# A change to a kernel

A Trainium2 kernel in Tile. Each change is traced through the code before it is run; then its result is given, and at the end why.

## The inputs

From the reference program:

~~~python
D_MODEL = 1024
BATCH = 1
SEQ = 256
DEPTH = 2
N_CONV_LAYERS = DEPTH // 2
N_MLA_LAYERS = DEPTH - N_CONV_LAYERS
CONV_WIDTH = 3
V_HEAD_DIM = 128
N_HEADS = D_MODEL // V_HEAD_DIM
QK_NOPE_DIM = 128
QK_ROPE_DIM = 64
KV_LORA_RANK = D_MODEL // 4
Q_LORA_RANK = 3 * D_MODEL // 8
D_FF = -(-8 * D_MODEL // (3 * 256)) * 256
ROPE_THETA = 10000.0
RMS_EPS = 1e-6
Q_BLOCK = 128
DEPTH_2 = 1
CHUNK = 64
LEFT_CHUNKS = 8
A_HEADS = 8
A_HEAD_DIM = 64
A_WIDTH = A_HEADS * A_HEAD_DIM
REL_CLIP = 128
B_HEADS = 4
B_HEAD_DIM = 128
B_WIDTH = B_HEADS * B_HEAD_DIM
CONV_K = 4
PEER_HEADS = 8
N_KEYS = 128
N_EXPERTS = N_KEYS * N_KEYS
PEER_TOPK = 16
D_KEY = 256
PEER_BLOCK = 128
EPS = 1e-6
IN_SIZES = [A_WIDTH, A_WIDTH, A_WIDTH, 2 * B_WIDTH, B_WIDTH, B_WIDTH, B_HEADS, B_HEADS, D_MODEL, D_MODEL]
IN_COLS = sum(IN_SIZES)
_drawn_inputs = setup_inputs
def setup_inputs(seed=0):
    out = dict(first_inputs(seed))
    for name, value in second_inputs(seed + 1).items():
        if name != "x":
            out[name + "_2"] = value
    return out
def setup_inputs(seed=0):
    import zlib
    import numpy as np
    out = dict(_drawn_inputs(seed))
    spreads = {}
    factors = {'conv_ffn_norm_g': 5.12,
     'kv_norm_g': 8.0,
     'kv_latent_norm_g': 8.0,
     'mla_norm_g': 8.0,
     'mla_q_norm_g': 8.0,
     'mla_ffn_norm_g': 5.635,
     'b_ada_2': 3.042,
     'norm1_g_2': 8.0,
     'conv_b_2': 200.0,
     'b_igate_2': 64.0,
     'rel_bias_2': 8.0,
     'mlstm_norm_g_2': 29.341,
     'norm2_g_2': 21.28,
     'final_g_2': 21.281}
    for name, (base, spread) in spreads.items():
        noise = np.random.default_rng([zlib.crc32(name.encode()), seed]).standard_normal(out[name].shape)
        drawn = base * np.exp(spread * noise) if base else spread * noise
        out[name] = __import__('jax').numpy.asarray(drawn.astype(out[name].dtype))
    for name, factor in factors.items():
        out[name] = (out[name] * factor).astype(out[name].dtype)
    return out
~~~

## The kernel

This version passes the check below. Parts that the changes do not touch are left out, as marked.

~~~python
import math
from contextlib import ExitStack, contextmanager
import numpy as np
import concourse.bass as bass
import concourse.tile as tile
from concourse import mybir
from concourse._compat import with_exitstack
F32 = mybir.dt.float32
F32R = mybir.dt.float32r
BF = mybir.dt.bfloat16
I32 = mybir.dt.int32
U32 = mybir.dt.uint32
# ... lines 13 to 16 left out
P = 128
TC = dict(schedule_with_timeline_sim=True)
D = 1024
KD = D // P
T = 256
NT = T // P
# ... lines 23 to 25 left out
ROPE_HALF = 32
NOPE, PE_DIM, VD, HEADS = 128, 64, 128, 8
# ... lines 28 to 30 left out
CH = 2048
HC = 1024
LAG = 5
C_ID, C_TRI, C_TRIU, C_IOTA, C_FREQ, C_PHASE = 0, 128, 256, 384, 512, 576
# ... lines 35 to 45 left out
def bcast_rows(ap, n, offset=0):
    return bass.AP(tensor=ap.tensor, offset=ap.offset + offset, ap=[[0, P], [1, n]])
@with_exitstack
def tile_kernel(ctx, tc, A, out, taps=None):
# ... lines 50 to 52 left out
    persist = ctx.enter_context(tc.tile_pool(name="persist", bufs=1))
    small = ctx.enter_context(tc.tile_pool(name="small", bufs=4))
    xpool = ctx.enter_context(tc.tile_pool(name="xpool", bufs=1))
    strm = ctx.enter_context(tc.tile_pool(name="strm", bufs=3))
# ... lines 57 to 62 left out
    def mmps(side=None):
        if side is None:
            turn[0] += 1
            side = turn[0] % turn[1] == 0
        if side:
            return psum.tile([P, 512], F32, name="mb", tag="mb", bufs=2)
        return psum.tile([P, 512], F32, name="mm", tag="mm", bufs=6)
    def accps():
        return psum.tile([P, 512], F32, name="acc", tag="mm", bufs=6)
    @contextmanager
    def prio(d):
        p = tc.cur_priority
        tc.cur_priority = max(0, p + d)
        try:
            yield
        finally:
            tc.cur_priority = p
    def in_order():
        return tc.manual_schedule(engines={mybir.EngineType.PE})
    cst = persist.tile([P, C_END], F32)
    nc.sync.dma_start(cst, A["consts"])
    ident = cst[:, C_ID:C_ID + P]
    tri = cst[:, C_TRI:C_TRI + P]
    triu = cst[:, C_TRIU:C_TRIU + P]
    iota = cst[:, C_IOTA:C_IOTA + P]
    ones = persist.tile([P, P], F32)
    nc.vector.memset(ones, 1.0)
    minus_half = persist.tile([P, 8], F32)
    nc.vector.memset(minus_half, -0.5)
    def chunk_halves(src, F=CH, side=False, bufs=3):
        pool, sfx = (side, "2") if side else (strm, "")
        raw = pool.tile([P, CH], F32, name="raw" + sfx, tag="raw" + sfx, bufs=3 if side else 2)
        nc.sync.dma_start(raw[:, :F], src)
        for a in range(0, F, HC):
            n = min(HC, F - a)
            hi = pool.tile([P, HC], F32R, name="whi" + sfx, tag="whi" + sfx, bufs=bufs)
            lo = pool.tile([P, HC], F32R, name="wlo" + sfx, tag="wlo" + sfx, bufs=bufs)
            nc.scalar.activation(hi[:, :n], raw[:, a:a + n], AF.Copy)
            nc.vector.tensor_sub(lo[:, :n], raw[:, a:a + n], hi[:, :n])
            yield hi, lo
    def split(hi, lo, src):
        nc.scalar.activation(hi, src, AF.Copy)
        nc.vector.tensor_sub(lo, src, hi)
    def mm(ps, lhsT, rhs, start, stop):
        nc.tensor.matmul(ps, lhsT, rhs, start=start, stop=stop, skip_group_check=True)
    def ws3(ps, W, X, first=True, last=True, late=False):
        n = len(W)
        seq = []
        if late:
            seq += [(W[k][0], X[k][0]) for k in range(n)]
            seq += [(W[k][1], X[k][0]) for k in range(n)]
            seq += [(W[k][0], X[k][1]) for k in range(n)]
        else:
            for k in range(n):
                seq += [(W[k][0], X[k][0]), (W[k][0], X[k][1]), (W[k][1], X[k][0])]
        for i, (w, x) in enumerate(seq):
            mm(ps, w, x, first and i == 0, last and i == len(seq) - 1)
    def ts3(pss, xh, xl, wh, wl, first, last):
        J = len(pss)
        for j in range(J):
            mm(pss[j], xh, wh[j], first, False)
        for j in range(J):
# ... lines 125 to 136 stand in the diff
        nc.gpsimd.tensor_scalar(ms, ss, 1.0 / n, EPS, op0=ALU.mult, op1=ALU.add)
        r = small.tile([P, m], F32, name="rs", tag=f"rs{m}")
        nc.gpsimd.tensor_tensor(r, ms, minus_half[:, :m], op=ALU.pow)
        return r
    def rstd_of(src, n, junk):
        ss = small.tile([P, 1], F32, name="ss", tag="ss")
        nc.scalar.activation(junk[:, :n], src, AF.Square, accum_out=ss)
        return rsqrt(ss, n)
    def load_row(name, n, src=None):
        g = rows.tile([P, D], F32, name="grow", tag="grow", bufs=3)
        nc.gpsimd.dma_start(g[:, :n], src if src is not None else bcast_rows(A[name], n))
        return g[:, :n]
    def xn_tile():
        return rows.tile([P, D], F32, name="xn", tag="xn", bufs=2)
    def junk_tile():
        return rows.tile([P, D], BF, name="junk", tag="junk", bufs=2)
    def to_T(src, nk, hi, lo, tt):
        for k0 in range(0, nk, 4):
            g = min(4, nk - k0)
            ps = mmps()
            for i in range(g):
                nc.tensor.transpose(ps[:, i * P:(i + 1) * P], src[:, (k0 + i) * P:(k0 + i + 1) * P], ident)
            pv = ps[:, :g * P].rearrange("p (g t) -> p g t", g=g)
            split(hi[:, k0:k0 + g, tt * P:(tt + 1) * P], lo[:, k0:k0 + g, tt * P:(tt + 1) * P], pv)
    def xT_tiles(pool, nk, tag):
        hi = pool.tile([P, nk, T], F32R, name=tag + "h", tag=tag + "h")
        lo = pool.tile([P, nk, T], F32R, name=tag + "l", tag=tag + "l")
        return hi, lo
    def xlist(hi, lo, nk):
        return [(hi[:, k, :], lo[:, k, :]) for k in range(nk)]
# ... lines 167 to 172 stand in the diff
            s = hres[:, tt, j * 512:(j + 1) * 512]
            nc.vector.tensor_add(s, s, acc[tt][j])
    def acc4():
        turn[1] = 2
        return [[accps() for _ in range(2)] for _ in range(NT)]
    class OutProj:
        def __init__(self, name, n, pool, done, lag=3, bufs=3):
            self.name, self.n, self.pool, self.done, self.lag, self.bufs = name, n, pool, done, lag, bufs
            self.pend, self.got, self.acc = [], {}, None
        def weights(self, j):
            if j not in self.got:
                i = j // 2 * 2
                self.got[i], self.got[i + 1] = list(chunk_halves(A[self.name][i // 2], side=self.pool, bufs=self.bufs))
            return self.got[j]
        def one(self, j, yh, yl, tt):
            wh, wl = self.weights(j)
            s = slice(tt * P, (tt + 1) * P)
            ts3(self.acc[tt], yh[:, s], yl[:, s], [wh[:, :512], wh[:, 512:]], [wl[:, :512], wl[:, 512:]],
                j == 0, j == self.n - 1)
        def push(self, *item):
            self.pend.append(item)
            if len(self.pend) > self.lag:
                x = self.pend.pop(0)
                self.acc = self.acc or acc4()
                for tt in range(NT):
                    self.one(*x, tt)
        def finish(self):
            self.acc = self.acc or acc4()
            while len(self.pend) > self.lag:
                x = self.pend.pop(0)
                for tt in range(NT):
                    self.one(*x, tt)
            with in_order():
                for tt in range(NT):
                    for x in self.pend:
                        self.one(*x, tt)
            for tt in range(NT):
                self.done(self.acc, tt)
            turn[1] = 4
    def norm_T(g, hi, lo, rs=None, tiles=range(NT)):
        for tt in tiles:
            r = rs[tt] if rs else rstd_of(hres[:, tt, :], D, junk_tile())
            xn = xn_tile()
            for j in range(2):
                o = slice(j * 512, (j + 1) * 512)
                nc.vector.scalar_tensor_tensor(xn[:, o], hres[:, tt, o], r, g[:, o], op0=ALU.mult, op1=ALU.mult)
            to_T(xn, KD, hi, lo, tt)
    MOD = dram.tile([6, D], F32, name="mods")
    CS = []
    def ffn(wk, gname, w13, w2, extra=None):
        g = load_row(gname, D)
        hi, lo = xT_tiles(xpool, KD, "pT")
        X = xlist(hi, lo, KD)
        NF = D_FF // P
        proj = OutProj(w2, NF, wk, residual, lag=LAG, bufs=LAG + 1)
        Ws = [list(chunk_halves(A[w13][0])), list(chunk_halves(A[w13][1], side=wk, bufs=LAG + 1))]
        h2h = wk.tile([P, 2, T], F32R, name="h2h")
        h2l = wk.tile([P, 2, T], F32R, name="h2l")
        for tt in range(NT):
            s = slice(tt * P, (tt + 1) * P)
            with prio(-200 * (1 - tt)):
                norm_T(g, hi, lo, tiles=[tt])
            ps = mmps()
            for f in range(2):
                tile_first(ps[:, f * T:(f + 1) * T], hi, lo, s, Ws[f], T)
            pv = ps.rearrange("p (f c t) -> p f c t", f=2, c=2)
            sg = wk.tile([P, 2, P], F32, name="sg", tag="sg", bufs=2)
            nc.scalar.activation(sg, pv[:, :, 0], AF.Silu)
            hr = wk.tile([P, 2, P], F32, name="hr", tag="hr", bufs=2)
            nc.vector.tensor_mul(hr, pv[:, :, 1], sg)
            pt = mmps()
            for f in range(2):
                nc.tensor.transpose(pt[:, f * P:(f + 1) * P], hr[:, f, :], ident)
            split(h2h[:, :, s], h2l[:, :, s], pt[:, :T].rearrange("p (f t) -> p f t", f=2))
        for f in range(2):
            proj.push(f, h2h[:, f, :], h2l[:, f, :])
        for f in range(2, NF):
            ps = mmps()
            W = list(chunk_halves(A[w13][f]))
# ... lines 252 to 264 left out
            split(hh, hl, hr)
            proj.push(f, hh, hl)
            if extra:
                extra(f)
        proj.finish()
    def conv_mixer(wk):
        g = load_row("conv_norm_g", D)
        cw = wk.tile([P, KD, 3], F32)
        nc.gpsimd.dma_start(cw, A["conv_w"])
        hi, lo = xT_tiles(xpool, KD, "pT")
        norm_T(g, hi, lo)
        X = xlist(hi, lo, KD)
        halves = iter(h for c in range(12) for h in chunk_halves(A["conv_w_in"][c]))
        proj = OutProj("conv_w_out", KD, wk, residual, lag=LAG, bufs=LAG + 1)
        for j in range(KD):
            pa = mmps()
            pb = mmps()
            for c, o in ((1, pa[:, :T]), (2, pa[:, T:]), (0, pb[:, :T])):
                hw, lw = next(halves)
# ... lines 284 to 286 left out
            nc.scalar.activation(gc, pa[:, :T], AF.Copy)
# ... lines 288 to 298 left out
            split(yh, yl, y)
            proj.push(j, yh, yl)
        proj.finish()
    def ada(wk):
        c = wk.tile([P, KD], F32, name="cc", tag="cc")
        nc.gpsimd.dma_start(c, A["c_2"])
# ... lines 305 to 307 left out
        def step(i):
# ... lines 309 to 312 left out
            raw = wk.tile([P, CH], F32, name="raw2", tag="raw2", bufs=3)
            nc.sync.dma_start(raw, A["w_ada_2"][i])
            for h in range(2):
                k = 2 * q + h
                s = raw[:, h * HC:(h + 1) * HC]
# ... lines 318 to 322 left out
                return
            b = wk.tile([1, D], F32, name="badaj", tag="badaj", bufs=1)
            nc.gpsimd.dma_start(b, A["b_ada_2"][None, m * D:(m + 1) * D])
            r = wk.tile([1, D], F32, name="modr", tag="modr", bufs=1)
            for j in range(2):
                ps = mmps(True)
                mm(ps, ones, ac[:, j * 512:(j + 1) * 512], True, True)
                nc.vector.tensor_add(r[:, j * 512:(j + 1) * 512], ps[0:1, :], b[:, j * 512:(j + 1) * 512])
            if m in (1, 4):
                gn = wk.tile([1, D], F32, name="gmod", tag="gmod", bufs=1)
                nc.gpsimd.dma_start(gn, A["norm1_g_2" if m == 1 else "norm2_g_2"][None, :])
                nc.vector.scalar_tensor_tensor(r, r, 1.0, gn, op0=ALU.add, op1=ALU.mult)
            nc.gpsimd.dma_start(MOD[m:m + 1, :], r)
        return step
# ... lines 337 to 343 stand in the diff
        nc.vector.tensor_copy(pf, pos)
        for tt in range(NT):
            ang = wk.tile([P, ROPE_HALF], F32, name="ang", tag="ang", bufs=2)
            nc.vector.tensor_scalar(ang, cst[:, C_FREQ:C_FREQ + ROPE_HALF], pf[:, tt:tt + 1], None, op0=ALU.mult)
            n = wk.tile([P, ROPE_HALF], F32, name="rn", tag="rn", bufs=2)
            magic = 12582912.0
            nc.vector.tensor_scalar(n, ang, 1.0 / (2.0 * math.pi), magic, op0=ALU.mult, op1=ALU.add)
            nc.vector.tensor_scalar(n, n, magic, None, op0=ALU.subtract)
            c1 = 6.28125
            c2 = float(np.float32(2.0 * math.pi - c1))
            c2 = float((np.array([c2], np.float32).view(np.uint32) & np.uint32(0xFFFFF000)).view(np.float32)[0])
            c3 = 2.0 * math.pi - c1 - c2
            for cc in (c1, c2, c3):
                nc.vector.scalar_tensor_tensor(ang, n, -cc, ang, op0=ALU.mult, op1=ALU.add)
            nc.vector.tensor_scalar(ang, ang, math.pi, -math.pi, op0=ALU.min, op1=ALU.max)
            nc.scalar.activation(cs[:, tt, 1, :], ang, AF.Sin)
            ab = wk.tile([P, ROPE_HALF], F32, name="rab", tag="rab", bufs=2)
            nc.vector.scalar_tensor_tensor(ab, ang, -1.0, ang, op0=ALU.mult, op1=ALU.max)
            nc.vector.tensor_scalar(ab, ab, -1.0, math.pi / 2, op0=ALU.mult, op1=ALU.add)
            nc.scalar.activation(cs[:, tt, 0, :], ab, AF.Sin)
        return cs
    def apply_rope(wk, dst, src, cs, tt, nh):
        cos = cs[:, tt, 0:1, :].to_broadcast([P, nh, ROPE_HALF])
        sin = cs[:, tt, 1:2, :].to_broadcast([P, nh, ROPE_HALF])
        a = wk.tile([P, nh, ROPE_HALF], F32, name="rpa", tag="rpa", bufs=2)
        b = wk.tile([P, nh, ROPE_HALF], F32, name="rpb", tag="rpb", bufs=2)
        x1, x2 = src[:, :, :ROPE_HALF], src[:, :, ROPE_HALF:]
        nc.vector.tensor_mul(a, x1, cos)
        nc.vector.tensor_mul(b, x2, sin)
        nc.vector.tensor_sub(dst[:, :, :ROPE_HALF], a, b)
        a2 = wk.tile([P, nh, ROPE_HALF], F32, name="rpa", tag="rpa", bufs=2)
        b2 = wk.tile([P, nh, ROPE_HALF], F32, name="rpb", tag="rpb", bufs=2)
        nc.vector.tensor_mul(a2, x1, sin)
        nc.vector.tensor_mul(b2, x2, cos)
        nc.vector.tensor_add(dst[:, :, ROPE_HALF:], a2, b2)
    def softmax4(wk, src0, src1, scale):
# ... lines 380 to 395 left out
        nc.vector.tensor_tensor(p0, p0, rc[:, :4, None].to_broadcast([P, 4, P]), op=ALU.mult)
        nc.vector.tensor_tensor(p1, p1, rc[:, 4:, None].to_broadcast([P, 4, T]), op=ALU.mult)
        return p0, p1
    def probsT(wk, p0, p1):
        t = [mmps() for _ in range(3)]
        for h in range(4):
            o = slice(h * P, (h + 1) * P)
            nc.tensor.transpose(t[0][:, o], p0[:, h, :], ident)
            nc.tensor.transpose(t[1][:, o], p1[:, h, :P], ident)
            nc.tensor.transpose(t[2][:, o], p1[:, h, P:], ident)
        pT0 = wk.tile([P, 4, T], F32, name="pT0", tag="pT0", bufs=2)
        pT1 = wk.tile([P, 4, P], F32, name="pT1", tag="pT1", bufs=2)
        v = [x.rearrange("p (h t) -> p h t", h=4) for x in t]
        nc.scalar.activation(pT0[:, :, :P], v[0], AF.Copy)
        nc.vector.tensor_copy(pT0[:, :, P:], v[1])
        nc.scalar.activation(pT1, v[2], AF.Copy)
# ... lines 412 to 472 stand in the diff
            ps = mmps()
            for i in range(2):
# ... lines 475 to 494 stand in the diff
            for q in range(2):
                wh = strm.tile([P, HC], F32R, name="whi", tag="whi")
                wl = strm.tile([P, HC], F32R, name="wlo", tag="wlo")
                split(wh[:, :768], wl[:, :768], raw[:, q * 768:(q + 1) * 768])
                ps = mmps()
                for i in range(2):
                    ws3(ps[:, i * T:(i + 1) * T],
                        [(wh[:, k * 256 + i * P:k * 256 + (i + 1) * P], wl[:, k * 256 + i * P:k * 256 + (i + 1) * P])
# ... lines 503 to 530 stand in the diff
            for i in range(4):
                h = 4 * g + i
# ... lines 533 to 546 stand in the diff
            for c in range(2):
                po = mmps()
                for i in range(2):
                    h = 4 * g + 2 * c + i
                    mm(po[:, i * T:(i + 1) * T], vt[:, 0, h * P:(h + 1) * P], pT0[:, 2 * c + i, :], True, False)
                    mm(po[:, i * T + P:(i + 1) * T], vt[:, 1, h * P:(h + 1) * P], pT1[:, 2 * c + i, :], False, True)
                oh = wk.tile([P, 2, T], F32R, name="hh", tag="hh", bufs=4)
                ol = wk.tile([P, 2, T], F32R, name="hl", tag="hl", bufs=4)
                split(oh, ol, po.rearrange("p (a t) -> p a t", a=2))
                res += [(4 * g + 2 * c + i, oh[:, i, :], ol[:, i, :]) for i in range(2)]
            return res
        s0 = scores(0)
# ... lines 559 to 567 stand in the diff
        xn = xn_tile()
        for j in range(2):
            o = slice(j * 512, (j + 1) * 512)
            nc.vector.scalar_tensor_tensor(xn[:, o], hres[:, tt, o], r, Gm[:, o], op0=ALU.mult, op1=ALU.mult)
            nc.vector.tensor_add(xn[:, o], xn[:, o], Sm[:, o])
        to_T(xn, KD, hi, lo, tt)
    def block2(wk):
        fg = load_row("final_norm_g", D)
        G1, S1 = mod_row(1), mod_row(0)
        hi, lo = xT_tiles(xpool, KD, "pT")
        for tt in range(NT):
            r = rstd_of(hres[:, tt, :], D, junk_tile())
            nc.vector.scalar_tensor_tensor(hres[:, tt, :], hres[:, tt, :], r, fg, op0=ALU.mult, op1=ALU.mult)
            r2 = rstd_of(hres[:, tt, :], D, junk_tile())
            modulate_T(hi, lo, tt, r2, G1, S1)
        X = xlist(hi, lo, KD)
        tap("x1", hres)
        def ws_cols(wname, ntile, evac):
            for c in range(ntile // 2):
                hs = list(chunk_halves(A[wname][c]))
                ps = mmps()
# ... lines 589 to 593 left out
        def ts_cols(wname, evac):
            pss = [mmps() for _ in range(NT)]
            k = 0
            for c in range(2):
                for hw, lw in chunk_halves(A[wname][c]):
                    for i in range(2):
                        o = slice(i * 512, (i + 1) * 512)
                        for tt in range(NT):
                            s = slice(tt * P, (tt + 1) * P)
                            ts3([pss[tt]], hi[:, k, s], lo[:, k, s], [hw[:, o]], [lw[:, o]], k == 0, k == KD - 1)
                        k += 1
            for tt in range(NT):
                evac(tt, pss[tt])
        wif = wk.tile([P, KD * 8], F32, name="wif")
        nc.gpsimd.dma_start(wif, A["w_if"])
        wifh = wk.tile([P, KD * 8], F32R, name="wifh")
        wifl = wk.tile([P, KD * 8], F32R, name="wifl")
        split(wifh, wifl, wif)
        bif = wk.tile([P, 8], F32, name="bif")
        nc.gpsimd.dma_start(bif, bcast_rows(A["b_if"], 8))
        cw = wk.tile([P, KD, 4], F32, name="cw2")
        nc.gpsimd.dma_start(cw, A["conv_w_2"])
        cb = wk.tile([P, KD], F32, name="cb2")
        nc.gpsimd.dma_start(cb, A["conv_b_2"])
        relb = wk.tile([P, A_HEADS, 2, P], F32, name="relb")
        nc.gpsimd.dma_start(relb, A["rel_bias_2"])
# ... lines 620 to 622 left out
        for tt in range(NT):
            s = slice(tt * P, (tt + 1) * P)
            ps = mmps()
            for k in range(KD):
                o = slice(k * 8, (k + 1) * 8)
                ts3([ps[:, :8]], hi[:, k, s], lo[:, k, s], [wifh[:, o]], [wifl[:, o]], k == 0, k == KD - 1)
# ... lines 629 to 638 left out
        ps = mmps()
        mm(ps[:, 0:4], triu, LF[:, 0, :], True, True)
        mm(ps[:, 4:8], ones, LF[:, 0, :], True, False)
        mm(ps[:, 4:8], triu, LF[:, 1, :], False, True)
# ... lines 643 to 647 left out
        pw = [mmps() for _ in range(NT)]
        for tt in range(NT):
            for h in range(4):
                nc.tensor.transpose(pw[tt][:, h * P:(h + 1) * P], Wc[:, tt, h:h + 1].to_broadcast([P, P]), ident)
        trib = tri[:, None, :].to_broadcast([P, 4, P])
        pv = [p.rearrange("p (h t) -> p h t", h=4) for p in pw]
        nc.vector.tensor_add(WD0, pv[0], trib)
        nc.scalar.activation(WD1[:, :, :P], pv[0], AF.Copy)
        nc.vector.tensor_add(WD1[:, :, P:], pv[1], trib)
        Ms = wk.tile([P, NT, 4], F32, name="Ms")
        DN = wk.tile([P, NT, 4], F32, name="DN")
        for tt, wd in ((0, WD0), (1, WD1)):
            nc.vector.tensor_reduce(Ms[:, tt, :], wd, axis=AX.X, op=ALU.max)
        nc.vector.tensor_scalar(Ms, Ms, 0.0, -1.0, op0=ALU.max, op1=ALU.mult)
        for tt, wd in ((0, WD0), (1, WD1)):
# ... lines 663 to 667 left out
        def evac_qkb(c, ps):
            z = wk.tile([P, 2, T + 4], F32, name="zq", tag="zq", bufs=2)
            nc.gpsimd.memset(z[:, :, 1:4], 0.0)
            nc.scalar.activation(z[:, :, 4:], ps, AF.Copy)
# ... lines 672 to 683 left out
        ts_cols("w_vb", lambda tt, ps: nc.scalar.activation(vb[:, tt, :], ps, AF.Copy))
# ... lines 685 to 688 left out
        pq = [mmps() for _ in range(3)]
        for h in range(4):
            mm(pq[0][:, h * P:(h + 1) * P], qkT[:, h, :P], qkT[:, 4 + h, :P], True, True)
        for h in range(4):
            mm(pq[1 + h // 2][:, (h % 2) * T:(h % 2 + 1) * T], qkT[:, h, P:], qkT[:, 4 + h, :], True, True)
# ... lines 694 to 705 left out
        for tt in range(NT):
            po = mmps()
            for h in range(4):
                o = slice(h * P, (h + 1) * P)
                mm(po[:, o], mT0[:, h, tt * P:(tt + 1) * P], vb[:, 0, o], True, not tt)
                if tt:
                    mm(po[:, o], mT1[:, h, :], vb[:, 1, o], False, True)
            nc.vector.tensor_tensor(HB[:, tt, :].rearrange("p (h d) -> p h d", h=4), po.rearrange("p (h d) -> p h d", h=4),
                                    dd[:, tt, :, None].to_broadcast([P, 4, P]), op=ALU.mult)
            for h in range(4):
                nc.scalar.activation(junk_tile()[:, :P], HB[:, tt, h * P:(h + 1) * P], AF.Square, accum_out=ss[:, tt, h:h + 1])
        r = rsqrt(ss.rearrange("p t h -> p (t h)"), B_DIM)
        for tt in range(NT):
            hv = HB[:, tt, :].rearrange("p (h d) -> p h d", h=4)
            nc.vector.tensor_tensor(hv, hv, r[:, tt * 4:tt * 4 + 4, None].to_broadcast([P, 4, P]), op=ALU.mult)
# ... lines 721 to 725 left out
        def evac_qa(c, ps):
            for i in range(2):
                o = slice(i * 64, (i + 1) * 64)
                nc.scalar.activation(qaT[o, 2 * c:2 * c + 2, i, :], ps[o], AF.Copy)
        kaT = wk.tile([P, 4, T], F32, name="kaT")
        ws_cols("w_qa", 4, evac_qa)
        ws_cols("w_ka", 4, lambda c, ps: nc.scalar.activation(kaT[:, 2 * c:2 * c + 2, :], ps, AF.Copy))
        va = wk.tile([P, NT, 512], F32, name="va")
        ts_cols("w_va", lambda tt, ps: nc.scalar.activation(va[:, tt, :], ps, AF.Copy))
        yah, yal = xT_tiles(wk, 4, "yaT")
        for g in range(2):
            sp = [mmps() for _ in range(3)]
            for i in range(4):
                h = 4 * g + i
                mm(sp[0][:, i * P:(i + 1) * P], qaT[:, h // 2, h % 2, :P], kaT[:, h // 2, :P], True, True)
            for i in range(4):
                h = 4 * g + i
                mm(sp[1 + i // 2][:, (i % 2) * T:(i % 2 + 1) * T], qaT[:, h // 2, h % 2, P:], kaT[:, h // 2, :], True, True)
# ... lines 744 to 753 left out
            po = mmps()
            for i in range(4):
# ... lines 756 to 758 left out
                mm(po[b:b + 64, o:o + T], va[:, 0, h * 64:(h + 1) * 64], pT0[:, i, :], True, False)
                mm(po[b:b + 64, o + P:o + T], va[:, 1, h * 64:(h + 1) * 64], pT1[:, i, :], False, True)
            split(yah[:, 2 * g:2 * g + 2, :], yal[:, 2 * g:2 * g + 2, :], po.rearrange("p (a t) -> p a t", a=2))
# ... lines 762 to 765 left out
        for tt in range(NT):
            nc.vector.scalar_tensor_tensor(HB[:, tt, :], sob[:, tt, :], 1.0, HB[:, tt, :], op0=ALU.add, op1=ALU.mult)
            nc.vector.tensor_scalar(HB[:, tt, :], HB[:, tt, :], 0.5, None, op0=ALU.mult)
            to_T(HB[:, tt, :], 4, ybh, ybl, tt)
# ... lines 770 to 775 left out
        def gated(acc, tt):
            for j in range(2):
                o = slice(j * 512, (j + 1) * 512)
                t = wk.tile([P, 512], F32, name="rt", tag="cvq", bufs=2)
                nc.vector.tensor_mul(t, acc[tt][j], GT1[:, o])
                nc.vector.tensor_add(hres[:, tt, o], hres[:, tt, o], t)
        proj = OutProj("w_out_2", KD, False, gated, lag=2)
        halves = iter(h for c in range(4) for h in chunk_halves(A["w_br"][c]))
        for j in range(KD):
            ps = mmps()
            hw, lw = next(halves)
# ... lines 787 to 797 left out
            nc.scalar.activation(yh, a, AF.Copy, scale=0.5)
            nc.vector.scalar_tensor_tensor(yl, a, 0.5, yh.bitcast(F32), op0=ALU.mult, op1=ALU.subtract)
            proj.push(j, yh, yl)
        proj.finish()
    with tc.tile_pool(name="wk1", bufs=1, reuse_waits="tile") as wk:
        conv_mixer(wk)
        tap("h1", hres)
# ... lines 805 to 812 left out
        tap("h2", hres)
    with tc.tile_pool(name="wk2", bufs=1, reuse_waits="tile") as wk:
        mla(wk)
        tap("h3", hres)
    with tc.tile_pool(name="wk3", bufs=1, reuse_waits="tile") as wk:
        ffn(wk, "mla_ffn_norm_g", "mla_ffn_w13", "mla_ffn_w2")
        tap("h4", hres)
    with tc.tile_pool(name="wk4", bufs=1, reuse_waits="tile") as wk:
        block2(wk)
        tap("x2", hres)
    hTh, hTl = xT_tiles(xpool, KD, "pT")
    G2, S2 = mod_row(4), mod_row(3)
    for tt in range(NT):
        r = rstd_of(hres[:, tt, :], D, junk_tile())
        modulate_T(hTh, hTl, tt, r, G2, S2)
    xs = dram.tile([P, NT, D], F32, name="xs")
    nc.gpsimd.dma_start(xs, hres)
# ... lines 830 to 840 left out
    g3 = pk.tile([P, 3, T], BF, name="g3")
    S = [take(2048) for _ in range(NT)]
    for c in range(8):
        hs = list(chunk_halves(A["w_peer_q"][c]))
        ps = mmps()
# ... lines 846 to 850 left out
        qh, ql = q2[:, 0, :], q2[:, 1, :]
        split(qh, ql, ps)
        kraw = pk.tile([P, 2 * P], F32, name="kraw", tag="kraw", bufs=1)
        nc.gpsimd.dma_start(kraw, A["peer_keys"][:, c * 2 * P:(c + 1) * 2 * P])
        kh = pk.tile([P, 2 * P], F32R, name="kh", tag="kh", bufs=1)
        kl = pk.tile([P, 2 * P], F32R, name="kl", tag="kl", bufs=1)
        split(kh, kl, kraw)
        pz = mmps()
        for tt in range(NT):
            for i in range(2):
                o = slice(i * P, (i + 1) * P)
                s = slice(i * T + tt * P, i * T + (tt + 1) * P)
                ts3([pz[:, (tt * 2 + i) * P:(tt * 2 + i + 1) * P]], qh[:, s], ql[:, s],
                    [kh[:, o]], [kl[:, o]], True, True)
        for tt in range(NT):
            nc.scalar.activation(S[tt][:, c * 256:(c + 1) * 256], pz[:, tt * 256:(tt + 1) * 256], AF.Copy)
    for tt in range(NT):
        tap(f"s{tt}", S[tt])
    def u_pair(c):
        hs = list(chunk_halves(A["peer_u"][c]))
        ps = mmps(False)
# ... lines 872 to 892 left out
    def topk(tt):
# ... lines 894 to 896 left out
        nc.gpsimd.tensor_tensor(cand.rearrange("p (h i j) -> p h i j", h=PH, i=16),
                                v4[:, :, 0, :, None].to_broadcast([P, PH, 16, 16]),
                                v4[:, :, 1, None, :].to_broadcast([P, PH, 16, 16]), op=ALU.add)
# ... lines 900 to 905 left out
        for q in range(2):
            e3 = cand.rearrange("p (k j) -> p k j", j=16)
            nc.vector.tensor_tensor(e3, cf[:, q * P:(q + 1) * P, None].to_broadcast([P, P, 16]),
                                    iota[:, None, :16].to_broadcast([P, P, 16]), op=ALU.is_equal)
            e4 = cand.rearrange("p (h k j) -> p h k j", h=PH, k=16)
            nc.gpsimd.tensor_tensor(e4, e4, i4[:, :, q, None, :].to_broadcast([P, PH, 16, 16]), op=ALU.mult)
            nc.vector.tensor_reduce(iw[:, q * P:(q + 1) * P], e3, axis=AX.X, op=ALU.add)
        tap(f"iw{tt}", iw)
        with prio(-LOW):
            ps = mmps(True)
            for q in range(2):
                nc.tensor.transpose(ps[:, q * P:(q + 1) * P], iw[:, q * P:(q + 1) * P], ident)
            nc.scalar.activation(iT[:, :, tt * P:(tt + 1) * P], ps[:, :2 * P].rearrange("p (q t) -> p q t", q=2), AF.Copy)
    def gates():
# ... lines 920 to 922 left out
        nc.vector.tensor_tensor(e3, b3, b3[:, :, 0:1].to_broadcast([P, 16, 16]), op=ALU.subtract)
        with prio(-LOW):
# ... lines 925 to 927 left out
        nc.vector.tensor_tensor(b3, e3, gsum[:, :, None].to_broadcast([P, 16, 16]), op=ALU.mult)
        for tt in range(NT):
            tap(f"gate{tt}", BV[:, tt * P:(tt + 1) * P])
        with prio(-LOW):
            ps = mmps(True)
            for tt in range(NT):
                nc.tensor.transpose(ps[:, tt * P:(tt + 1) * P], BV[:, tt * P:(tt + 1) * P], ident)
            nc.scalar.activation(gT, ps[:, :T], AF.Copy)
# ... lines 936 to 940 left out
    with prio(LOW):
# ... lines 942 to 946 left out
    def weights8(half, t0):
        ps = mmps(True)
        n = 8
        one = pk.tile([P, n * 384], BF, name="one", tag="one", bufs=2)
# ... lines 951 to 954 left out
        ts = slice(t0, t0 + n)
        nc.vector.tensor_tensor(B, iota[:, None, :].to_broadcast([P, n, P]), iT[:, 1, ts, None].to_broadcast([P, n, P]), op=ALU.is_equal)
        nc.vector.tensor_tensor(E, io[:, None, :].to_broadcast([P, n, 64]), iT[:, 0, ts, None].to_broadcast([P, n, 64]), op=ALU.is_equal)
        for i in range(3):
            nc.gpsimd.tensor_tensor(Aw[:, i], E, g3[:, i, ts, None].to_broadcast([P, n, 64]), op=ALU.mult)
        with prio(-2 * LOW):
            for t in range(n):
                o = ps[:, t * 64:(t + 1) * 64]
                for i in range(3):
                    mm(o, B[:, t, :], Aw[:, i, t, :], i == 0, i == 2)
        v = ST[half][:, :, t0:t0 + n].rearrange("p i t -> p t i")
        nc.vector.tensor_tensor(v, ps.rearrange("p (t i) -> p t i", t=n), v, op=ALU.mult)
    def v_split(c):
# ... lines 968 to 970 left out
        split(ah, al, ST[half][:, o:o + 2, :])
        return ah, al, list(chunk_halves(A["peer_v"][c]))
    def v_half(x, i, tt, first=False, last=False):
        ah, al, hs = x
        wh, wl = hs[i]
        s = slice(tt * P, (tt + 1) * P)
        ts3(acc[tt], ah[:, i, s], al[:, i, s], [wh[:, :512], wh[:, 512:]], [wl[:, :512], wl[:, 512:]], first, last)
    with prio(LOW):
# ... lines 979 to 982 left out
    with prio(LOW):
# ... lines 984 to 998 left out
    nc.gpsimd.dma_start(ge[:, 1, :], bcast_rows(A["final_g_2"], D))
# ... lines 1000 to 1005 left out
    with in_order():
        for tt in range(NT):
            for i in range(2):
                v_half(x, i, tt, last=i == 1)
    for tt in range(NT):
# ... lines 1011 to 1065 left out
    at = np.cumsum([0, 512, 512, 512, 1024, 512, 512, 4, 4, 1024, 1024])
# ... lines 1067 to 1088 left out
def kernel(**inputs):
# ... lines 1090 to 1093 left out
    A = {n: nc.dram_tensor("in_" + n, v.shape, mybir.dt.from_np(v.dtype), kind="ExternalInput").ap()
# ... lines 1095 to 1100 left out
~~~

## The check

Each version is built for the chip and then run in the instruction-level simulator with its race detector on. The run must end, and the outputs must be finite and agree with the reference within bounds. A version can fail by a data race, a semaphore race, a deadlock, NaN or inf, wrong values, a read of memory that it has not written, or a refusal by the build. The simulator fills memory that was never written with NaN and refuses most reads of bytes that still belong to an earlier tile. Tile gives a tile its slot at its first write; tiles of one tag take their slots in the order in which the code first writes them, while other ready work may be reordered; a deadlock over slots is found when the kernel is built.

## Change 1, to the kernel above

~~~diff
--- before.py
+++ after.py
@@ -125,12 +125,15 @@
             mm(pss[j], xh, wl[j], False, False)
         for j in range(J):
             mm(pss[j], xl, wh[j], False, last)
-    def tile_first(o, xh, xl, s, halves, n):
-        for a, (wh, wl) in enumerate(halves):
-            ks = [(a * KD // 2 + i, slice(i * n, (i + 1) * n)) for i in range(KD // 2)]
-            for x, w in ((xh, wh), (xh, wl), (xl, wh)):
-                for k, c in ks:
-                    mm(o, x[:, k, s], w[:, c], k == 0 and w is wh and x is xh, k == KD - 1 and x is xl)
+    def ts_parts(o, parts, first=True, last=True):
+        for a, part in enumerate(parts):
+            for q in range(3):
+                for i, (xh, xl, wh, wl) in enumerate(part):
+                    mm(o, xl if q == 2 else xh, wl if q == 1 else wh, first and a + q + i == 0,
+                       last and a == len(parts) - 1 and q == 2 and i == len(part) - 1)
+    def tile_first(o, xh, xl, s, halves, n, per=KD // 2, first=True, last=True, k0=0):
+        ts_parts(o, [[(xh[:, k0 + a * per + i, s], xl[:, k0 + a * per + i, s], wh[:, i * n:(i + 1) * n], wl[:, i * n:(i + 1) * n])
+                      for i in range(per)] for a, (wh, wl) in enumerate(halves)], first, last)
     def rsqrt(ss, n):
         m = ss.shape[1]
         ms = small.tile([P, m], F32, name="ms", tag=f"ms{m}")
@@ -167,6 +170,10 @@
     rows_pool = tc.tile_pool(name="rows", bufs=1)
     rows = rows_pool.__enter__()
     hres = rows.tile([P, NT, D], F32, name="hres")
+    identb = rows.tile([P, P], BF)
+    nc.vector.tensor_copy(identb, ident)
+    trib = rows.tile([P, P], BF)
+    nc.vector.tensor_copy(trib, tri)
     nc.sync.dma_start(hres, A["x"])
     def residual(acc, tt):
         for j in range(2):
@@ -337,7 +344,7 @@
     def mod_row(m):
         return load_row(None, D, bcast_rows(MOD, D, m * D))
     def rope_tables(wk):
-        cs = persist.tile([P, NT, 2, ROPE_HALF], F32, name="rope")
+        cs = rows.tile([P, NT, 2, ROPE_HALF], F32, name="rope")
         pos = wk.tile([P, NT], I32, name="pos")
         nc.gpsimd.dma_start(pos, A["positions"])
         pf = wk.tile([P, NT], F32, name="posf")
@@ -412,61 +419,83 @@
         return pT0, pT1
     def mla(wk):
         cs = CS[0]
+        KVL, QL = 256, 384
+        KW = KVL + PE_DIM
         gk = load_row("kv_norm_g", D)
         gq = load_row("mla_norm_g", D)
         hi, lo = xT_tiles(xpool, KD, "pT")
         hq, lq = xT_tiles(wk, KD, "xQ")
-        rs = [rstd_of(hres[:, tt, :], D, junk_tile()) for tt in range(NT)]
-        norm_T(gk, hi, lo, rs)
-        norm_T(gq, hq, lq, rs)
-        def down(wname, n, xh, xl):
-            pss = [mmps()[:, :n] for _ in range(NT)]
-            k = 0
+        dkh = wk.tile([P, KD, KW], F32R, name="dkh", tag="qnT")
+        dkl = wk.tile([P, KD, KW], F32R, name="dkl", tag="qpT")
+        for c in range(2):
+            raw = strm.tile([P, CH], F32, name="raw", tag="raw", bufs=2)
+            nc.sync.dma_start(raw[:, :4 * KW], A["w_dkv"][c])
+            for q in range(2):
+                k = 4 * c + 2 * q
+                split(dkh[:, k:k + 2, :].rearrange("p k n -> p (k n)"), dkl[:, k:k + 2, :].rearrange("p k n -> p (k n)"),
+                      raw[:, 2 * q * KW:2 * (q + 1) * KW])
+        def dq_halves():
             for c in range(2):
                 raw = strm.tile([P, CH], F32, name="raw", tag="raw", bufs=2)
-                nc.sync.dma_start(raw[:, :4 * n], A[wname][c])
+                nc.sync.dma_start(raw[:, :4 * QL], A["mla_w_dq"][c])
                 for q in range(2):
                     wh = strm.tile([P, HC], F32R, name="whi", tag="whi")
                     wl = strm.tile([P, HC], F32R, name="wlo", tag="wlo")
-                    split(wh[:, :2 * n], wl[:, :2 * n], raw[:, 2 * q * n:2 * (q + 1) * n])
-                    for i in range(2):
-                        o = slice(i * n, (i + 1) * n)
-                        for tt in range(NT):
-                            s = slice(tt * P, (tt + 1) * P)
-                            ts3([pss[tt]], xh[:, k, s], xl[:, k, s], [wh[:, o]], [wl[:, o]], k == 0, k == KD - 1)
-                        k += 1
-            return pss
-        KVL = 256
-        QL = 384
+                    split(wh[:, :2 * QL], wl[:, :2 * QL], raw[:, 2 * q * QL:2 * (q + 1) * QL])
+                    yield wh, wl
+        dq = dq_halves()
+        dqw = [next(dq) for _ in range(3)]
+        ckv, cq = [None] * NT, [None] * NT
+        for tt in range(NT):
+            s = slice(tt * P, (tt + 1) * P)
+            with prio(-300 * (1 - tt)):
+                rs = {tt: rstd_of(hres[:, tt, :], D, junk_tile())}
+                norm_T(gk, hi, lo, rs, [tt])
+                norm_T(gq, hq, lq, rs, [tt])
+            ckv[tt] = mmps()[:, :KW]
+            ts_parts(ckv[tt], [[(hi[:, k, s], lo[:, k, s], dkh[:, k, :], dkl[:, k, :]) for k in range(a, a + 4)]
+                               for a in (0, 4)])
+            cq[tt] = mmps()[:, :QL]
+            tile_first(cq[tt], hq, lq, s, dqw, QL, 2, True, False)
+        dqw = [next(dq)]
+        for tt in range(NT):
+            tile_first(cq[tt], hq, lq, slice(tt * P, (tt + 1) * P), dqw, QL, 2, False, True, 6)
         gl = load_row("kv_latent_norm_g", KVL)
         ch, cl = xT_tiles(wk, 2, "cT")
         kpeT = wk.tile([P, T], F32, name="kpeT")
-        ckv = down("w_dkv", 320, hi, lo)
-        for tt in range(NT):
-            craw = wk.tile([P, 320], F32, name="craw", tag="craw", bufs=2)
-            nc.scalar.activation(craw, ckv[tt], AF.Copy)
-            r = rstd_of(craw[:, :KVL], KVL, junk_tile())
-            cn = wk.tile([P, KVL], F32, name="cn", tag="cn", bufs=2)
-            nc.vector.scalar_tensor_tensor(cn, craw[:, :KVL], r, gl, op0=ALU.mult, op1=ALU.mult)
-            to_T(cn, 2, ch, cl, tt)
+        for tt in range(NT):
+            with prio(-400):
+                r = rstd_of(ckv[tt][:, :KVL], KVL, junk_tile())
+                cn = wk.tile([P, KVL], F32, name="cn", tag="cn", bufs=2)
+                nc.vector.scalar_tensor_tensor(cn, ckv[tt][:, :KVL], r, gl, op0=ALU.mult, op1=ALU.mult)
+                craw = wk.tile([P, 1, PE_DIM], F32, name="craw", tag="craw", bufs=2)
+                nc.scalar.activation(craw[:, 0, :], ckv[tt][:, KVL:], AF.Copy)
+                to_T(cn, 2, ch, cl, tt)
             kp = wk.tile([P, 2, 64], F32, name="kp", tag="kp", bufs=2)
-            apply_rope(wk, kp[:, 0:1, :], craw[:, KVL:].rearrange("p (o d) -> p o d", o=1), cs, tt, 1)
+            apply_rope(wk, kp[:, 0:1, :], craw, cs, tt, 1)
             nc.gpsimd.tensor_copy(kp[:, 1, :], kp[:, 0, :])
             ps = mmps()
             nc.tensor.transpose(ps[:, :P], kp.rearrange("p a d -> p (a d)"), ident)
             nc.scalar.activation(kpeT[:, tt * P:(tt + 1) * P], ps[:, :P], AF.Copy)
         gqn = load_row("mla_q_norm_g", QL)
         qh, ql = xT_tiles(wk, 3, "qT")
-        cq = down("mla_w_dq", QL, hq, lq)
-        for tt in range(NT):
-            craw = wk.tile([P, QL], F32, name="qraw", tag="qraw", bufs=2)
-            nc.scalar.activation(craw, cq[tt], AF.Copy)
-            r = rstd_of(craw, QL, junk_tile())
-            cn = wk.tile([P, QL], F32, name="qn", tag="qn", bufs=2)
-            nc.vector.scalar_tensor_tensor(cn, craw, r, gqn, op0=ALU.mult, op1=ALU.mult)
-            to_T(cn, 3, qh, ql, tt)
+        for tt in range(NT):
+            with prio(-400):
+                r = rstd_of(cq[tt], QL, junk_tile())
+                cn = wk.tile([P, QL], F32, name="qn", tag="qn", bufs=2)
+                nc.vector.scalar_tensor_tensor(cn, cq[tt], r, gqn, op0=ALU.mult, op1=ALU.mult)
+                to_T(cn, 3, qh, ql, tt)
         kT = wk.tile([P, HEADS, T], F32, name="kT", tag="xQh")
         vt = wk.tile([P, NT, D], F32, name="vt", tag="xQl")
+        wv = list(chunk_halves(A["w_ukv"][1]))
+        for tt in range(NT):
+            pss = [mmps() for _ in range(2)]
+            s = slice(tt * P, (tt + 1) * P)
+            for k in range(2):
+                ts3(pss, ch[:, k, s], cl[:, k, s], [wv[k][0][:, :512], wv[k][0][:, 512:]],
+                    [wv[k][1][:, :512], wv[k][1][:, 512:]], k == 0, k == 1)
+            for j in range(2):
+                nc.scalar.activation(vt[:, tt, j * 512:(j + 1) * 512], pss[j], AF.Copy)
         wk_h = list(chunk_halves(A["w_ukv"][0]))
         CX = xlist(ch, cl, 2)
         for h in range(0, HEADS, 2):
@@ -475,20 +504,30 @@
                 o = (h + i) * P
                 ws3(ps[:, i * T:(i + 1) * T], [(wk_h[k][0][:, o:o + P], wk_h[k][1][:, o:o + P]) for k in range(2)], CX)
             nc.scalar.activation(kT[:, h:h + 2, :], ps.rearrange("p (a t) -> p a t", a=2), AF.Copy)
-        wv = list(chunk_halves(A["w_ukv"][1]))
-        for tt in range(NT):
-            pss = [mmps() for _ in range(2)]
-            s = slice(tt * P, (tt + 1) * P)
-            for k in range(2):
-                ts3(pss, ch[:, k, s], cl[:, k, s], [wv[k][0][:, :512], wv[k][0][:, 512:]],
-                    [wv[k][1][:, :512], wv[k][1][:, 512:]], k == 0, k == 1)
-            for j in range(2):
-                nc.scalar.activation(vt[:, tt, j * 512:(j + 1) * 512], pss[j], AF.Copy)
-        qnT = wk.tile([P, HEADS, T], F32, name="qnT")
-        qpT = wk.tile([P, HEADS // 2, 2, T], F32, name="qpT")
+        qnT = wk.tile([P, HEADS, T], F32, name="qnT", tag="qnT")
+        qpT = wk.tile([P, HEADS // 2, 2, T], F32, name="qpT", tag="qpT")
         nc.gpsimd.memset(qpT[0:64, :, 1, :], 0.0)
         nc.gpsimd.memset(qpT[64:128, :, 0, :], 0.0)
         QX = xlist(qh, ql, 3)
+        pss = [mmps() for _ in range(NT)]
+        for a, (wh, wl) in enumerate(chunk_halves(A["mla_w_uq"][2], 1536)):
+            for tt in range(NT):
+                s = slice(tt * P, (tt + 1) * P)
+                for k in range(2 - a):
+                    o = slice(k * 512, (k + 1) * 512)
+                    ts3([pss[tt]], qh[:, 2 * a + k, s], ql[:, 2 * a + k, s], [wh[:, o]], [wl[:, o]], a + k == 0, a == 1)
+        for tt in range(NT):
+            qp = wk.tile([P, HEADS, 64], F32, name="qp", tag="qp", bufs=2)
+            nc.scalar.activation(qp.rearrange("p h d -> p (h d)"), pss[tt], AF.Copy)
+            qr = wk.tile([P, HEADS, 64], F32, name="qr", tag="qr", bufs=2)
+            apply_rope(wk, qr, qp, cs, tt, HEADS)
+            ps = mmps()
+            for i in range(4):
+                nc.tensor.transpose(ps[:, i * P:(i + 1) * P], qr[:, 2 * i:2 * i + 2, :].rearrange("p a d -> p (a d)"), ident)
+            pv = ps.rearrange("p (g t) -> p g t", g=4)
+            for i in range(2):
+                o = slice(i * 64, (i + 1) * 64)
+                nc.scalar.activation(qpT[o, :, i, tt * P:(tt + 1) * P], pv[o], AF.Copy)
         for c in range(2):
             raw = strm.tile([P, CH], F32, name="raw", tag="raw", bufs=2)
             nc.sync.dma_start(raw[:, :1536], A["mla_w_uq"][c])
@@ -503,28 +542,6 @@
                          for k in range(3)], QX)
                 h = c * 4 + q * 2
                 nc.scalar.activation(qnT[:, h:h + 2, :], ps.rearrange("p (a t) -> p a t", a=2), AF.Copy)
-        raw = strm.tile([P, CH], F32, name="raw", tag="raw", bufs=2)
-        nc.sync.dma_start(raw[:, :1536], A["mla_w_uq"][2])
-        pss = [mmps() for _ in range(NT)]
-        for k in range(3):
-            wh = strm.tile([P, HC], F32R, name="whi", tag="whi")
-            wl = strm.tile([P, HC], F32R, name="wlo", tag="wlo")
-            split(wh[:, :512], wl[:, :512], raw[:, k * 512:(k + 1) * 512])
-            for tt in range(NT):
-                s = slice(tt * P, (tt + 1) * P)
-                ts3([pss[tt]], qh[:, k, s], ql[:, k, s], [wh[:, :512]], [wl[:, :512]], k == 0, k == 2)
-        for tt in range(NT):
-            qp = wk.tile([P, HEADS, 64], F32, name="qp", tag="qp", bufs=2)
-            nc.scalar.activation(qp.rearrange("p h d -> p (h d)"), pss[tt], AF.Copy)
-            qr = wk.tile([P, HEADS, 64], F32, name="qr", tag="qr", bufs=2)
-            apply_rope(wk, qr, qp, cs, tt, HEADS)
-            ps = mmps()
-            for i in range(4):
-                nc.tensor.transpose(ps[:, i * P:(i + 1) * P], qr[:, 2 * i:2 * i + 2, :].rearrange("p a d -> p (a d)"), ident)
-            pv = ps.rearrange("p (g t) -> p g t", g=4)
-            for i in range(2):
-                o = slice(i * 64, (i + 1) * 64)
-                nc.scalar.activation(qpT[o, :, i, tt * P:(tt + 1) * P], pv[o], AF.Copy)
         scale = (NOPE + PE_DIM) ** -0.5
         def scores(g):
             out = [mmps() for _ in range(3)]
@@ -533,14 +550,16 @@
                 o = out[0][:, i * P:(i + 1) * P]
                 mm(o, qnT[:, h, :P], kT[:, h, :P], True, False)
                 mm(o, qpT[:, h // 2, h % 2, :P], kpeT[:, :P], False, False)
-                mm(o, ident, tri, False, True)
+            v = [out[0].rearrange("p (h t) -> p h t", h=4)] + [x.rearrange("p (h t) -> p h t", h=2) for x in out[1:]]
+            mm(v[0], identb, trib[:, None, :].to_broadcast([P, 4, P]), False, True)
             for i in range(4):
                 h = 4 * g + i
                 o = out[1 + i // 2][:, (i % 2) * T:(i % 2 + 1) * T]
                 mm(o, qnT[:, h, P:], kT[:, h, :], True, False)
                 mm(o, qpT[:, h // 2, h % 2, P:], kpeT, False, False)
-                mm(o[:, P:], ident, tri, False, True)
-            return [out[0].rearrange("p (h t) -> p h t", h=4)] + [x.rearrange("p (h t) -> p h t", h=2) for x in out[1:]]
+                if i % 2:
+                    mm(v[1 + i // 2][:, :, P:], identb, trib[:, None, :].to_broadcast([P, 2, P]), False, True)
+            return v
         def values(g, p0, p1):
             pT0, pT1 = probsT(wk, p0, p1)
             res = []
@@ -559,9 +578,20 @@
         s1 = scores(1)
         p = softmax4(wk, s0[0], s0[1:], scale)
         q = softmax4(wk, s1[0], s1[1:], scale)
-        proj = OutProj("mla_w_o", KD, False, residual)
+        proj = OutProj("mla_w_o", KD, False, residual, lag=4)
+        wq = [wk.tile([P, 2, HC], F32R, name="woq", tag=t) for t in ("qnT", "qpT")]
+        def last_two():
+            raw = strm.tile([P, CH], F32, name="raw", tag="raw", bufs=2)
+            nc.sync.dma_start(raw, A["mla_w_o"][3])
+            for i in range(2):
+                split(wq[0][:, i, :], wq[1][:, i, :], raw[:, i * HC:(i + 1) * HC])
+                proj.got[6 + i] = (wq[0][:, i, :], wq[1][:, i, :])
         for g, x in ((0, p), (1, q)):
             for y in values(g, *x):
+                if y[0] == 6:
+                    for j in (0, 2, 4):
+                        proj.weights(j)
+                    proj.weights(6)
                 proj.push(*y)
         proj.finish()
     def modulate_T(hi, lo, tt, r, Gm, Sm):
~~~

### Trace

1. The hunks, in order.
 - `tile_first` is rewritten over a new `ts_parts`, with `per`, `first`, `last`, `k0`.
 - `rows` gains `identb` and `trib`, bf16 [128,128]. `rope` moves from `persist` to `rows`.
 - In `mla`, `down` goes. `dkh`/`dkl` take tags `qnT`/`qpT`; `dq_halves` uses `whi`/`wlo`; `ckv` and `cq` stay in PSUM and are normalised from there.
 - The `wv`/`vt` block moves ahead of `kT`.
 - `qnT`/`qpT` get explicit tags. The rope part of q moves ahead of the nope part and uses `chunk_halves(..., 1536)`.
 - In `scores` the mask becomes one bf16 matmul per bank, after several heads.
 - `OutProj("mla_w_o", ...)` gets `lag=4`; `wq` and `last_two` are added, plus a prefetch when `y[0] == 6`.

2. `tile_first` in `ffn`: halves 0 and 1, `per=4`. Start is `first and a + q + i == 0`, true only at a=q=i=0. Stop is at a=1, q=2, i=3. x index is 4a+i, weight columns i·n. This is the old sequence. For `cq`: three halves, per=2, k 0..5, no stop; then one half with `k0=6`, k 6 and 7, no start, stop at the end. Each `cq[tt]` has its own PSUM tile, so no other start clears its bits. Closed by `first and a + q + i == 0`.

3. Are `identb`, `trib` and `rope` written before being read? `nc.vector.tensor_copy(identb, ident)` and the `trib` copy stand where `rows` is set up, long before `scores`. `block2` binds its own local `trib`, which does not affect `mla`. `rope` is read only through `CS[0]`, inside the life of `rows`. Closed.

4. `dkh` is [128, 8, 320] fp32r, 10240 B per partition, in a tag whose other tenant `qnT` is 8·256·4 = 8192 B. Tags `qnT` and `qpT` grow by 2048 B each, 4096 in all. `craw` shrinks by 2·1024 B and `qraw` (2·1536 B) goes, 5120 B returned. `rows` gains 512 B plus the 512 B of `rope` that `persist` loses. Growth is negative in `wk2` and small in `rows`; no space question remains.
 Both dkh chunks are written for k 0..7 (k = 4c+2q, two each) before `ts_parts` reads them. `qnT` and the `qpT` memsets come after the last `ckv` matmul and are held by its release. Closed.

5. Does the `dq` stream block on `whi`'s three slots? `dqw` takes three halves; both tt trips use them; then `next(dq)` takes the fourth. Its slot is that of half 0, released after `tile_first(cq[1])`, which does not need the fourth half. Closed.

6. PSUM slots while four results stay live: per tt there are four `to_T` calls, then `ckv`, `cq`. Counting calls from any start, the held tiles are calls 5, 6, 11, 12, with residues 1, 2, 3, 0 mod 4. One is therefore in `mb` (2 slots) and three in `mm` (6 slots); both tags keep free slots. `scalar_tensor_tensor(cn, ckv[tt][:, :KVL], r, gl, ...)` has one PSUM tensor input, which the Trainium skill's PSUM page allows. Closed.

7. The rope part of q: `chunk_halves` with F=1536 yields 1024 then 512 columns. a=0 gives k=0,1; a=1 gives k=0 only, `range(2 - a)`. Start at a+k=0, stop at a=1. The x index 2a+k is 0, 1, 2. Closed. Moving `wv` ahead of `wk_h` only exchanges two pairs of halves, each consumed by its own block.

8. `scores`: is the later mask still an addition? In bank `out[0]`, head i=0 writes columns 0..127 with start, then adds the rope term; head 1 does the same at 128..255, head 2, head 3. Each start is a `first_mm` on all four quadrants of that bank. The Trainium skill's PSUM page states that `first_mm` clears the written bits of the whole 2 KiB bank, not only of the columns written. After head 3's start, the bits of columns 0..383 are clear; head 3 sets only 384..511. Then `mm(v[0], identb, trib..., False, True)` covers all 512 columns without start: columns 384..511 accumulate, columns 0..383 are overwritten with the mask. The same happens in `out[1]`: head i=1's start clears head 0's bits, and the mask at `[:, :, P:]` replaces head 0's columns 128..255. The removed `mm(o, ident, tri, False, True)` followed each head before the next start. By that page the scores of most heads are lost: finite, wrong values.

9. `OutProj` for `mla_w_o`: is the lag within the slots? The call gives `lag=4` and leaves `bufs=3`, with `pool` False, so `chunk_halves` uses `strm` tags `whi`/`wlo` with 3 slots.
 - `last_two` would put halves 6 and 7 into `wq`, but no line calls it; the loop has `proj.weights(6)`, which goes to `chunk_halves`. The `wq` tiles are never written and so never take a slot.
 - Pushes 0..3 only queue. Push 4 pops 0: `weights(0)` takes halves 0 and 1. Push 5 pops 1.
 - At y=6, `weights(2)`, `(4)`, `(6)` name halves 2..7. Half 2 takes slot 2, half 3 the slot of half 0 and half 4 that of half 1; both were used by earlier matmuls.
 - Half 5 waits for half 2. Push 6 pops 2, which needs only half 2, so half 5 can follow. Push 7 pops 3, so half 6 follows.
 - `finish`: `pend` is 4, 5, 6, 7. Half 7 needs the slot of half 4.

10. When is half 4 released? Under `with in_order():`, the loop is tt outer, x inner, so PE's order is one(4,0), one(5,0), one(6,0), one(7,0), one(4,1), ... Half 4's last reader is one(4,1). That stands behind one(7,0), which reads half 7, which cannot be written until half 4 leaves its slot. Halves 4, 5 and 6 occupy all three slots and all have tt=1 readers pending.
 Could one(4,1) go ahead? `in_order` is `tc.manual_schedule(engines={mybir.EngineType.PE})`, which fixes PE in code order. The other calls match this need: `lag=LAG, bufs=LAG + 1` in `ffn` and `conv_mixer`, `lag=2` with three buffers in `block2`, and formerly lag 3 with three. Four pending halves over three slots form a cycle on every schedule.

11. Weighing. Two faults stand. The slot cycle of step 10 is found when the kernel is built, before any value is computed. The mask overwrite of step 8 would need a run. The slot cycle is therefore met first: forecast a deadlock over the `whi`/`wlo` slots of `strm` in `proj.finish()` of `mla`.

Verdict before the run: it deadlocks (chance of passing: 3 in 100).

### Result

The version deadlocked.

~~~text
DeadlockException: Deadlock detected!
Tile grow_6095 (needed by I-6096, InstDMACopy from kernel.py::150) is waiting for a slot of tag 'grow' (without tag= or offset=, a tile's tag is its name) of pool 'rows' (bufs=3); all of that tag's slots are held by grow_4172, grow_6091, grow_6093.
Tile whi_4085 (needed by I-4087, InstActivation from kernel.py::100) is waiting for a slot of tag 'whi' (without tag= or offset=, a tile's tag is its name) of pool 'strm' (bufs=3); all of that tag's slots are held by whi_4071, whi_4075, whi_4081.
If the tiles on a line above must be live at the same time, raise bufs= for their tag or give some of them another tag.
  line 1127, in kernel: with tile.TileContext(nc, **TC) as tc:
~~~

## Trying a fix

Step 10 found this cycle: `whi_4085` is half 7, and `whi_4071`, `whi_4075`, `whi_4081` are halves 4, 5 and 6. `grow_6095` merely queues behind work this blocks. The added `proj.weights(6)` needs to be `last_two()`. Step 8's mask overwrite is mended too.

~~~diff
--- before.py
+++ after.py
@@ -546,18 +546,18 @@
         def scores(g):
             out = [mmps() for _ in range(3)]
+            v = [out[0].rearrange("p (h t) -> p h t", h=4)] + [x.rearrange("p (h t) -> p h t", h=2) for x in out[1:]]
+            mm(v[0], identb, trib[:, None, :].to_broadcast([P, 4, P]), True, False)
             for i in range(4):
                 h = 4 * g + i
                 o = out[0][:, i * P:(i + 1) * P]
-                mm(o, qnT[:, h, :P], kT[:, h, :P], True, False)
-                mm(o, qpT[:, h // 2, h % 2, :P], kpeT[:, :P], False, False)
-            v = [out[0].rearrange("p (h t) -> p h t", h=4)] + [x.rearrange("p (h t) -> p h t", h=2) for x in out[1:]]
-            mm(v[0], identb, trib[:, None, :].to_broadcast([P, 4, P]), False, True)
+                mm(o, qnT[:, h, :P], kT[:, h, :P], False, False)
+                mm(o, qpT[:, h // 2, h % 2, :P], kpeT[:, :P], False, True)
             for i in range(4):
                 h = 4 * g + i
                 o = out[1 + i // 2][:, (i % 2) * T:(i % 2 + 1) * T]
-                mm(o, qnT[:, h, P:], kT[:, h, :], True, False)
-                mm(o, qpT[:, h // 2, h % 2, P:], kpeT, False, False)
-                if i % 2:
-                    mm(v[1 + i // 2][:, :, P:], identb, trib[:, None, :].to_broadcast([P, 2, P]), False, True)
+                if i % 2 == 0:
+                    mm(v[1 + i // 2][:, :, P:], identb, trib[:, None, :].to_broadcast([P, 2, P]), True, False)
+                mm(o, qnT[:, h, P:], kT[:, h, :], False, False)
+                mm(o, qpT[:, h // 2, h % 2, P:], kpeT, False, True)
             return v
         def values(g, p0, p1):
@@ -592,5 +592,5 @@
                     for j in (0, 2, 4):
                         proj.weights(j)
-                    proj.weights(6)
+                    last_two()
                 proj.push(*y)
         proj.finish()
~~~

Only halves 4 and 5 keep `whi`/`wlo` slots in `finish()`; 6 and 7 use 8192 B in each of the 10240 B tags `qnT` and `qpT`, after the scores. Each bank now has one start, on the mask; the heads overlap it, add there, and overwrite its cleared columns. The risks are mask values held in bf16 and faults elsewhere in the change that the failed build hid; both look small. Chance of passing: 85 in 100.

The patched version passed the check.

The run confirms that both patched faults are gone for the simulator; the patched version was not run on a chip. The `grow` line went with no edit to that tag, so it was a consequence. The patch cures the slot cycle and keeps one bf16 mask matmul per bank, at the cost of each bank's head matmuls now following its mask. No run tested the mask hunks alone, so their need is not proven.

## Why change 1 failed

One rule decides this failure, and it is the code's own: weight halves still pending in `finish()` are revisited under `in_order()`, so they must fit their slots or live elsewhere; lag 3 over three slots did. The Trainium skill's PSUM page gives the rule for the second fault, which the build did not reach: a start clears the written bits of the whole bank in the quadrants it writes, so whatever is added must precede the next start there or share one. The removed per-head mask did so.

On a chip. The build stops while the instructions are being ordered, so no program exists and nothing reaches a chip.

The trace in hindsight. Steps 9 and 10 decided it, and the message bears them out. Step 6 is false in "per tt there are four `to_T` calls": `to_T` is called twice per tt and takes two `mmps` tiles each time, so the count of 5, 6, 11, 12 stands. The overwrite of step 8 was never run, because the build stopped first; the patched version puts the mask first, as the only start of its bank, so it does not have it.

To carry over. When a lag is raised on a loop that revisits every pending weight tile in a fixed engine order, count the pending tiles against the slots of their tag. Check that a helper meant to hold the excess elsewhere is actually called. When matmuls that share a PSUM bank are merged or moved, check which start clears the bits that a later one adds onto.
